# A change to a kernel

A Trainium2 kernel in Tile. Each change is traced through the code before it is run; then its result is given, and at the end why.

## The inputs

From the reference program:

~~~python
D_MODEL = 1024
BATCH = 1
SEQ = 1024
DEPTH = 1
CHUNK = 64
EPS = 1e-6
GDN_HEADS = 4
GDN_DK = 128
GDN_DV = 128
GDN_CONV = 4
ATT_HEADS = 8
ATT_DH = 64
ATT_BAND = 9
REL_CLIP = 128
D_FF = 2816
FFN_CONV = 3
KEY_A = GDN_HEADS * GDN_DK
VAL_A = GDN_HEADS * GDN_DV
WIDTH_B = ATT_HEADS * ATT_DH
IN_SIZES = (KEY_A, KEY_A, VAL_A, VAL_A, GDN_HEADS, GDN_HEADS,
            WIDTH_B, WIDTH_B, WIDTH_B, D_MODEL, D_MODEL)
IN_SPLITS = tuple(sum(IN_SIZES[:i + 1]) for i in range(len(IN_SIZES) - 1))
D_IN = sum(IN_SIZES)
CONV_A = 2 * KEY_A + VAL_A
kernel_name = "hybrid_gdn_bandattn_convffn"
_drawn_inputs = setup_inputs
def setup_inputs(seed: int = 0) -> dict:
    key = jax.random.key(seed)
    ks = jax.random.split(key, 20)
    f32 = jnp.float32
    nrm = lambda k, shape, s: jax.random.normal(k, shape, f32) * s
    gain = lambda k, shape: 1.0 + 0.02 * jax.random.normal(k, shape, f32)
    dt = jnp.exp(jax.random.uniform(ks[4], (DEPTH, GDN_HEADS), f32, np.log(1e-3), np.log(1e-1)))
    return {
        "x": nrm(ks[0], (BATCH, SEQ, D_MODEL), 1.0),
        "norm_mix_w": gain(ks[1], (DEPTH, D_MODEL)),
        "w_in": nrm(ks[2], (DEPTH, D_MODEL, D_IN), D_MODEL ** -0.5),
        "conv_qkv_w": nrm(ks[3], (DEPTH, GDN_CONV, CONV_A), GDN_CONV ** -0.5),
        "a_log": jnp.log(jax.random.uniform(ks[5], (DEPTH, GDN_HEADS), f32, 1.0, 16.0)),
        "dt_bias": dt + jnp.log(-jnp.expm1(-dt)),
        "gdn_norm_w": gain(ks[6], (DEPTH, GDN_DV)),
        "w_branch_a": nrm(ks[7], (DEPTH, VAL_A, D_MODEL), VAL_A ** -0.5),
        "w_branch_b": nrm(ks[8], (DEPTH, WIDTH_B, D_MODEL), WIDTH_B ** -0.5),
        "rel_bias": nrm(ks[9], (DEPTH, ATT_HEADS, 2 * REL_CLIP + 1), 0.5),
        "w_out": nrm(ks[10], (DEPTH, D_MODEL, D_MODEL), D_MODEL ** -0.5),
        "norm_ffn_w": gain(ks[11], (DEPTH, D_MODEL)),
        "w_up": nrm(ks[12], (DEPTH, D_MODEL, 2 * D_FF), D_MODEL ** -0.5),
        "conv_ffn_w": nrm(ks[13], (DEPTH, FFN_CONV, 2 * D_FF), FFN_CONV ** -0.5),
        "conv_ffn_b": nrm(ks[14], (DEPTH, 2 * D_FF), 0.02),
        "w_down": nrm(ks[15], (DEPTH, D_FF, D_MODEL), D_FF ** -0.5),
        "norm_final_w": gain(ks[16], (D_MODEL,)),
    }
def setup_inputs(seed=0):
    import zlib
    import numpy as np
    out = dict(_drawn_inputs(seed))
    spreads = {}
    factors = {'norm_mix_w': 4.481,
     'gdn_norm_w': 7.719,
     'norm_ffn_w': 13.458,
     'conv_ffn_b': 13.927,
     'norm_final_w': 8.202,
     'rel_bias': 3.069}
    for name, (base, spread) in spreads.items():
        noise = np.random.default_rng([zlib.crc32(name.encode()), seed]).standard_normal(out[name].shape)
        drawn = base * np.exp(spread * noise) if base else spread * noise
        out[name] = __import__('jax').numpy.asarray(drawn.astype(out[name].dtype))
    for name, factor in factors.items():
        out[name] = (out[name] * factor).astype(out[name].dtype)
    return out
~~~

## The kernel

This version passes the check below. Parts that the changes do not touch are left out, as marked.

~~~python
import itertools
import concourse.bass as bass
import concourse.tile as tile
from concourse import bass_utils, mybir
from concourse._compat import with_exitstack
from contextlib import ExitStack
F32 = mybir.dt.float32
F32R = mybir.dt.float32r
AF = mybir.ActivationFunctionType
ALU = mybir.AluOpType
AX = mybir.AxisListType
PSUM = bass.MemoryType.PSUM
DRAM = bass.MemoryType.DRAM
P = 128
D = 1024
KT = D // P
T = 1024
NT = T // P
HN = 512
CH = 64
GH = 4
AH = 8
FF = 2816
FT = FF // P
EPS = 1e-6
NEG = -1.0e30
# ... lines 27 to 29 left out
OUT = (0, 3, 5, 3, 8)
APP = (10, 10, 10, 2)
APK = (7, 4, 3, None)
QN = (7, 3, 4, 5)
PR0 = 1
GFILL = (4, 4, 5, 5, 4)
PRI = 4000
AHEAD = 2
BAND = 640
@with_exitstack
def hybrid_kernel(ctx: ExitStack, tc: tile.TileContext, a):
    nc = tc.nc
    last = {}
    def mm(*args, **kw):
        last["mm"] = nc.tensor.matmul(*args, **kw).ins
    def behind(key="mm"):
        return tc.issue_after(last[key])
    cst = ctx.enter_context(tc.tile_pool(name="cst", bufs=1))
    wst = ctx.enter_context(tc.tile_pool(name="wst", bufs=2))
    sml = ctx.enter_context(tc.tile_pool(name="sml", bufs=8))
    stg = ctx.enter_context(tc.tile_pool(name="stg", bufs=2))
    bigx = ExitStack()
    big = bigx.enter_context(tc.tile_pool(name="big", bufs=1))
    dp = ctx.enter_context(tc.tile_pool(name="dp", bufs=1, space=DRAM))
    BH = big.tile([P, KT, T], F32R, name="BH")
    BL = big.tile([P, KT, T], F32R, name="BL")
    ident = cst.tile([P, P], F32, name="ident")
    mhalf = cst.tile([P, 16], F32, name="mhalf")
    nc.vector.memset(mhalf, -0.5)
    ones = cst.tile([P, 1], F32, name="ones")
    nc.vector.memset(ones, 1.0)
    def rsqrt(out, in_):
        n = in_.shape[-1]
        nc.gpsimd.tensor_tensor(out=out, in0=in_, in1=mhalf[:, 0:n], op=ALU.pow)
    def split(src, hi, lo, eng=None):
        nc.scalar.copy(hi, src)
        (eng or nc.gpsimd).tensor_tensor(out=lo, in0=src, in1=hi.bitcast(F32), op=ALU.subtract)
    def load_w(src, eng=None):
        nk = src.shape[1]
        raw = wst.tile([P, nk, P], F32, tag="raw", name="wraw")
        nc.sync.dma_start(raw, src)
        hi = wst.tile([P, nk, P], F32R, tag="hi", name="whi")
        lo = wst.tile([P, nk, P], F32R, tag="lo", name="wlo")
        split(raw, hi, lo, eng)
        return hi, lo
    def proj_into(ps, w, xh, xl, nk, e):
        wh, wl = w
        s = slice(e * HN, (e + 1) * HN)
        for k in range(nk):
            mm(ps[:, s], wh[:, k, :], xh[:, k, s], start=k == 0, stop=False)
            mm(ps[:, s], wh[:, k, :], xl[:, k, s], start=False, stop=False)
            mm(ps[:, s], wl[:, k, :], xh[:, k, s], start=False, stop=k == nk - 1)
    def proj(pool, w, xh, xl, nk):
        wh, wl = w
        ps = pool.tile([P, T], F32, tag="mm", name="psproj")
        for k in range(nk):
            for w_, x_, st, sp in ((wh, xh, k == 0, False), (wh, xl, False, False), (wl, xh, False, k == nk - 1)):
                for e in range(2):
                    s = slice(e * HN, (e + 1) * HN)
                    mm(ps[:, s], w_[:, k, :], x_[:, k, s], start=st, stop=sp)
        return ps
    def xs(x, k, s):
        return x[k][:, s] if isinstance(x, list) else x[:, k, s]
    side = []
    at = {}
    def proj_half(w, xh, xl, nk, e, ps=None):
        wh, wl = w
        if ps is None:
            ps = psP.tile([P, HN], F32, tag="p", name="psph")
# ... lines 99 to 109 left out
    def norm_tile(t, xt, wb, pool, psum, tag):
        junk = pool.tile([P, D], F32, tag="nh", name="junk")
        ssq = sml.tile([P, 1], F32, tag="ssq", name="ssq")
        nc.scalar.activation(junk, xt, AF.Square, accum_out=ssq)
        ms = sml.tile([P, 1], F32, tag="ms", name="ms")
        nc.vector.tensor_scalar(out=ms, in0=ssq, scalar1=1.0 / D, scalar2=EPS, op0=ALU.mult, op1=ALU.add)
        rs = sml.tile([P, 1], F32, tag="rs", name="rs")
        rsqrt(rs, ms)
        ht = pool.tile([P, D], F32, tag="nh", name="ht")
        nc.vector.scalar_tensor_tensor(out=ht, in0=xt, scalar=rs, in1=wb, op0=ALU.mult, op1=ALU.mult)
        s = slice(t * P, (t + 1) * P)
        for e in range(2):
            ps = psum.tile([P, HN], F32, tag=tag, name="pst")
# ... lines 123 to 130 left out
    psP = psx.enter_context(tc.tile_pool(name="psP", bufs=2, space=PSUM))
    psy = ExitStack()
    psa = psy.enter_context(tc.tile_pool(name="psa", bufs=3, space=PSUM))
    psc = psy.enter_context(tc.tile_pool(name="psc", bufs=3, space=PSUM))
    dO = dp.tile([GH, P, T], F32, name="dO")
    dG = dp.tile([2 * KT, P, T], F32, name="dG")
    def gate(i):
        w = load_w(a["w_tiles"][4 * GH + 12 + i])
        gt = stg.tile([P, T], F32, tag="gt", name="gt")
        for e in range(2):
            ps, s = proj_half(w, BH, BL, KT, e)
            nc.vector.tensor_mul(gt[:, s], ps, rb[:, s])
            nc.scalar.activation(gt[:, s], gt[:, s], AF.Tanh, scale=0.5)
            if e == 0:
                yield
        nc.sync.dma_start(dG[i], gt)
        yield
    gates = itertools.chain.from_iterable(gate(i) for i in range(2 * KT))
    def weave(main, fill, n_main, n_fill):
        done = 0
        for i, _ in enumerate(main):
            while done * n_main < (i + 1) * n_fill:
                next(fill, None)
                done += 1
        for _ in fill:
            pass
    gx = ExitStack()
    gw = gx.enter_context(tc.tile_pool(name="gw", bufs=1, reuse_waits="tile"))
    gp = gx.enter_context(tc.tile_pool(name="gp", bufs=1, reuse_waits="tile"))
    gc = gx.enter_context(tc.tile_pool(name="gc", bufs=1, reuse_waits="tile"))
    gd = gx.enter_context(tc.tile_pool(name="gd", bufs=2, space=DRAM))
    ones2 = gc.tile([P, P], F32, name="ones2")
    nc.vector.memset(ones2, 1.0)
    prm = gc.tile([P, 129], F32, name="prm")
    nc.sync.dma_start(prm, a["prm"])
    nw = prm[:, 49:57]
    rb = cst.tile([P, T], F32, name="rb")
    ws = []
    def first_split(e, step, wk=None):
        s = slice(e * HN, (e + 1) * HN)
        for q in range(2):
            xT = gp.tile([P, 4, HN], F32, tag="WQ", name="xT", bufs=3)
# ... lines 173 to 182 left out
    def first_rms(e):
        s = slice(e * HN, (e + 1) * HN)
        psr = psa.tile([P, HN], F32, tag="a", name="psrb")
        for i in range(4):
            xt = gp.tile([P, D], F32, tag=("Kd", "U")[i % 2], name="xt", bufs=2)
            nc.sync.dma_start(xt, a["x"][(4 * e + i) * P:(4 * e + i + 1) * P, :])
            ssq = sml.tile([P, 1], F32, tag="ssq", name="ssq")
            nc.scalar.activation(xt, xt, AF.Square, accum_out=ssq)
            ms = sml.tile([P, 1], F32, tag="ms", name="ms")
            nc.vector.tensor_scalar(out=ms, in0=ssq, scalar1=1.0 / D, scalar2=EPS, op0=ALU.mult, op1=ALU.add)
            rs = sml.tile([P, 1], F32, tag="rs", name="rs")
            rsqrt(rs, ms)
            dg = gp.tile([P, P], F32, tag=("Zt", "tmp", "Z11", "B1")[i], name="dg")
# ... lines 196 to 198 left out
    wraw = wst.tile([P, KT, P], F32, tag="raw", name="wraw")
    whi = wst.tile([P, KT, P], F32R, tag="hi", name="whi")
    wlo = wst.tile([P, KT, P], F32R, tag="lo", name="wlo")
    def first_w(k0, k1):
        k = slice(k0, k1)
        nc.sync.dma_start(wraw[:, k], a["w_tiles"][GH][:, k])
        split(wraw[:, k], whi[:, k], wlo[:, k], nc.vector)
# ... lines 206 to 211 left out
    wba2 = gp.tile([P, KT, 32], F32R, tag="mb", name="wba2")
# ... lines 213 to 222 left out
    wraw, whi, wlo = (gw.tile([P, KT, P], dt, tag=tg, name="wv") for dt, tg in ((F32, "sq"), (F32R, "nKs"), (F32R, "Vs")))
# ... lines 224 to 228 left out
    cm = gp.tile([P, 640], F32, tag="O", name="cm")
# ... lines 230 to 232 left out
    cn = gc.tile([P, 384], F32, name="cn")
# ... lines 234 to 236 left out
    baf = gp.tile([P, T], F32, tag="zs", name="baf")
    def ba_half(e):
        s = slice(e * HN, (e + 1) * HN)
        psb = psc.tile([P, HN], F32, tag="c", name="psba")
        for k in range(KT):
            mm(psb[0:32], wba2[:, k, :], BH[:, k, s], start=k == 0, stop=False)
            mm(psb[0:32], wba2[:, k, :], BL[:, k, s], start=False, stop=k == KT - 1)
        nc.vector.tensor_mul(baf[0:32, s], psb[0:32], rb[0:32, s])
    fold = gc.tile([32, 8], F32, name="fold")
    nc.sync.dma_start(fold, a["fold"])
    def decays():
        psg = psa.tile([P, HN], F32, tag="a", name="psbat")
# ... lines 249 to 251 left out
        beta = gc.tile([P, NT, GH], F32, name="beta")
# ... lines 253 to 255 left out
        tt = gc.tile([P, NT, GH], F32, name="tt")
        nc.vector.tensor_tensor(out=tt, in0=bav[:, :, GH:8], in1=dtb.unsqueeze(1).broadcast_to([P, NT, GH]), op=ALU.add)
        mx = gc.tile([P, NT, GH], F32, name="mx")
        nc.vector.tensor_scalar_max(mx, tt, 0.0)
        na = gc.tile([P, NT, GH], F32, name="na")
        nc.vector.scalar_tensor_tensor(out=na, in0=mx, scalar=-2.0, in1=tt, op0=ALU.mult, op1=ALU.add)
        y = gc.tile([P, NT, GH], F32, name="y")
        nc.scalar.activation(y, na, AF.Exp)
        u1 = gc.tile([P, NT, GH], F32, name="u1")
        nc.vector.tensor_scalar_add(u1, y, 1.0)
        lnu = gc.tile([P, NT, GH], F32, name="lnu")
        nc.scalar.activation(lnu, u1, AF.Ln)
        dl = gc.tile([P, NT, GH], F32, name="dl")
        nc.vector.scalar_tensor_tensor(out=dl, in0=u1, scalar=-1.0, in1=y, op0=ALU.add, op1=ALU.subtract)
        ru = gc.tile([P, NT, GH], F32, name="ru")
# ... lines 271 to 274 left out
        g = gc.tile([P, NT, GH], F32, name="g")
        nc.vector.tensor_tensor(out=g, in0=lnu, in1=nea.unsqueeze(1).broadcast_to([P, NT, GH]), op=ALU.mult)
        ghi = gc.tile([P, NT, GH], F32R, name="ghi")
        glo = gc.tile([P, NT, GH], F32R, name="glo")
        split(g, ghi, glo)
        mleR = gc.tile([P, P], F32R, name="mleR")
        nc.scalar.copy(mleR, mle)
        mgtR = gc.tile([P, P], F32R, name="mgtR")
        nc.scalar.copy(mgtR, mgt)
        psd = psa.tile([P, HN], F32, tag="a", name="psdec")
# ... lines 285 to 287 left out
        eg = gc.tile([P, 5, NT, GH], F32, name="eg")
        nc.scalar.activation(eg.rearrange("p f n h -> p (f n h)"), psd[:, 0:160], AF.Exp)
        neg0 = gc.tile([P, NT, GH], F32, name="neg0")
        nc.vector.tensor_scalar_mul(neg0, eg[:, 0], -1.0)
        ngt64 = gc.tile([P, CH], F32, name="ngt64")
# ... lines 293 to 296 left out
    for i in range(2):
        t_ = gp.tile([P, NT, P], F32, name=f"ptA{i}")
        nc.gpsimd.memset(t_, 0.0)
        ptA.append(t_)
    for i in range(1):
        t_ = gp.tile([P, NT, P], F32, name=f"zt{i}")
        nc.gpsimd.memset(t_, 0.0)
        zts.append(t_)
    def bc3(ap, n):
        return ap.unsqueeze(2).broadcast_to([P, NT, n])
    def conv_silu(ti, out, w=None, ps0=None):
        w = w or load_w(a["w_tiles"][ti])
        tail = sml.tile([P, 4], F32, tag="tail", name="tail")
        for e in range(2):
            ps, s = proj_half(w, BH, BL, KT, e, ps0 and ps0(e))
            u = gw.tile([P, 4 + HN], F32, tag="u", name="u", bufs=2)
# ... lines 313 to 319 left out
            acc = gw.tile([P, HN], F32, tag="acc", name="acc", bufs=2)
# ... lines 321 to 324 left out
            th = gw.tile([P, HN], F32, tag="th", name="th", bufs=2)
# ... lines 326 to 332 left out
    def gdn_qkv(h, w=(None, None, None), ps0=None):
        WQ = gp.tile([P, NT, 256], F32, tag="WQ", name="WQ", bufs=3)
        kf = gw.tile([P, T], F32, tag="kf", name="kf")
        vf = gw.tile([P, T], F32, tag="vf", name="vf")
        return {"h": h, "WQ": WQ, "kf": kf, "vf": vf}, [
            conv_silu(GH + h, lambda e, s: kf[:, s], w[0]),
            conv_silu(h, lambda e, s: WQ[:, 4 * e:4 * e + 4, 64:192], w[1]),
            conv_silu(2 * GH + h, lambda e, s: vf[:, s], w[2], ps0)]
    def gdn_prep(c):
# ... lines 342 to 345 left out
        for m_, n_ in zip(m64, ("gs", "gi")):
            gh = gp.tile([P, NT, CH], F32R, tag="gmh", name=n_ + "h")
            gl = gp.tile([P, NT, CH], F32R, tag="gml", name=n_ + "l")
# ... lines 349 to 352 left out
        nKs = gw.tile([P, NT, P], F32, tag="nKs", name="nKs")
        Kd = gp.tile([P, NT, P], F32, tag="Kd", name="Kd", bufs=2)
        Vs = gw.tile([P, NT, P], F32, tag="Vs", name="Vs")
        ssk = gp.tile([P, NT], F32, tag="ssk", name="ssk", bufs=2)
        rk = gp.tile([P, NT], F32, tag="rk", name="rk", bufs=2)
        bv = gp.tile([P, NT], F32, tag="bv", name="bv", bufs=2)
        nb = gp.tile([P, NT], F32, tag="nb", name="nb", bufs=2)
        nks = gp.tile([P, NT], F32, tag="nks", name="nks", bufs=2)
        jk = gp.tile([P, P], F32, tag="jk", name="jk")
        pks = []
        for e in range(2):
            psk = psa.tile([P, HN], F32, tag="a", name="psk")
# ... lines 365 to 379 left out
    def gdn_prep2(c):
        h, WQ, kf, vf, nKs, Vs, nks, bv, nb, gms, m64 = (c[n] for n in ("h", "WQ", "kf", "vf", "nKs", "Vs", "nks", "bv", "nb", "gms", "m64"))
        for e in range(2):
            psv = psa.tile([P, HN], F32, tag="a", name="psv")
# ... lines 384 to 387 left out
        psd = psa.tile([P, HN], F32, tag="a", name="psd")
        mm(psd, mleR, gms[0][0], start=True, stop=False)
        mm(psd, mleR, gms[0][1], start=False, stop=True)
        decb = gp.tile([P, NT, CH], F32, tag="decb", name="decb")
        nc.scalar.activation(decb.rearrange("p n j -> p (n j)"), psd, AF.Exp)
        mb = gp.tile([P, NT, CH], F32, tag="mb", name="mb")
        nc.gpsimd.tensor_tensor(out=mb, in0=ngt64.unsqueeze(1).broadcast_to([P, NT, CH]), in1=bc3(nb, CH), op=ALU.mult)
        psd2 = psa.tile([P, HN], F32, tag="a", name="psd2")
        mm(psd2, mgtR, gms[1][0], start=True, stop=False)
        mm(psd2, mgtR, gms[1][1], start=False, stop=True)
        decT = gp.tile([P, NT, CH], F32, tag="decT", name="decT")
        nc.scalar.activation(decT.rearrange("p n j -> p (n j)"), psd2, AF.Exp)
        nc.vector.tensor_tensor(out=decT, in0=decT, in1=m64[1], op=ALU.mult)
        psG = psa.tile([P, HN], F32, tag="a", name="psG")
# ... lines 402 to 405 left out
        nL = gp.tile([P, NT, CH], F32, tag="nL", name="nL")
        nc.vector.tensor_tensor(out=nL, in0=psG.rearrange("p (n j) -> p n j", j=CH), in1=decb, op=ALU.mult)
        nc.gpsimd.tensor_tensor(out=nL, in0=nL, in1=mb, op=ALU.mult)
        dL = gd.tile([4, NT, 32, 32], F32, tag="dL", name="dL")
# ... lines 410 to 412 left out
        Lr = gp.tile([P, 32, 32], F32, tag="Lr", name="Lr")
        nc.sync.dma_start(Lr, bass.AP(tensor=dL.tensor, offset=dL.offset, ap=[[1024, 32], [0, 4], [1, 1024]]))
        c.update(decT=decT, nL=nL, Lr=Lr)
        psQ = psa.tile([P, HN], F32, tag="a", name="psQ")
# ... lines 417 to 429 left out
    def gdn_solve_start(c):
        Zt = gp.tile([P, 8, 32], F32, tag="Zt", name="Zt")
        tmp = gp.tile([P, 8, 32], F32, tag="tmp", name="tmp")
        nc.vector.tensor_copy(tmp, E8)
        nc.vector.tensor_copy(Zt[:, :, 0:1], E8[:, :, 0:1])
        c.update(Zt=Zt, tmp=tmp)
        solve_step(c, 1)
    def solve_step(c, i):
        Zt, tmp, Lr = c["Zt"], c["tmp"], c["Lr"]
        nc.vector.tensor_tensor(out=tmp[:, :, 0:i], in0=Zt[:, :, 0:i],
                                in1=Lr[:, i:i + 1, 0:i].broadcast_to([P, 8, i]), op=ALU.mult)
        nc.vector.tensor_reduce(out=Zt[:, :, i:i + 1], in_=tmp[:, :, 0:i + 1], axis=AX.X, op=ALU.add)
    def gdn_solve(c):
        for i in range(2, 32):
            solve_step(c, i)
        Zt = c["Zt"]
        dZ = gd.tile([4, NT, 32, 32], F32, tag="dZ", name="dZ")
        nc.sync.dma_start(bass.AP(tensor=dZ.tensor, offset=dZ.offset, ap=[[256, P], [1, 256]]),
                          Zt.rearrange("p a c -> p (a c)"))
        zt = zts[0]
        for b in range(4):
            r = slice(b * 32, (b + 1) * 32)
            nc.sync.dma_start(zt[r, :, r], dZ[b].rearrange("n a c -> a n c"))
    def gdn_apply(c):
        nL, zt = c["nL"], zts[0]
        Z11 = gp.tile([P, NT, 32], F32, tag="Z11", name="Z11")
        psx1 = psa.tile([P, HN], F32, tag="a", name="psB1")
        B1 = gp.tile([P, NT, 32], F32, tag="B1", name="B1")
        psx2 = psa.tile([P, HN], F32, tag="a", name="psZ21")
# ... lines 459 to 469 left out
        U = gp.tile([P, NT, P], F32, tag="U", name="U", bufs=2)
        for q in range(2):
            n = slice(4 * q, 4 * q + 4)
            psW = psa.tile([P, HN], F32, tag="a", name="psW")
# ... lines 474 to 478 left out
            psU = psa.tile([P, HN], F32, tag="a", name="psU")
# ... lines 480 to 483 left out
    def gdn_chain(c):
        h, WQ, U, Kd, pt = c["h"], c["WQ"], c["U"], c["Kd"], c["pt"]
        O = gp.tile([P, NT, P], F32, tag="O", name="O")
        c["O"] = O
        S = gp.tile([P, P], F32, tag="S", name="S", bufs=3)
        nc.vector.memset(S, 0.0)
        for p in range(NT):
            for e in range(2):
                r = slice(e * CH, (e + 1) * CH)
                rx = slice((1 - e) * CH, (2 - e) * CH)
                ps = psc.tile([P, P], F32, tag="c", name="psws")
# ... lines 495 to 497 left out
                ps2 = psc.tile([P, P], F32, tag="c", name="pss")
                mm(ps2, Kd[r, p, :], U[r, p, :], start=True, stop=True)
                S2 = gp.tile([P, P], F32, tag="S", name="S", bufs=3)
                last["dve"] = nc.vector.scalar_tensor_tensor(out=S2, in0=S, scalar=eg[:, 3 + e, p, h:h + 1], in1=ps2,
                                                             op0=ALU.mult, op1=ALU.add).ins
                S = S2
            ps3 = psc.tile([P, P], F32, tag="c", name="pso")
# ... lines 505 to 507 left out
    def gdn_z(c):
        h = c["h"]
        w = load_w(a["w_tiles"][3 * GH + h])
        zs = gp.tile([P, T], F32, tag="zs", name="zs")
        for e in range(2):
            ps, s = proj_half(w, BH, BL, KT, e)
            th = gw.tile([P, HN], F32, tag="th", name="zth", bufs=2)
            nc.vector.tensor_mul(zs[:, s], ps, rb[:, s])
            nc.scalar.activation(th, zs[:, s], AF.Tanh, scale=0.5)
            nc.vector.scalar_tensor_tensor(out=zs[:, s], in0=th, scalar=1.0, in1=zs[:, s], op0=ALU.add, op1=ALU.mult)
            yield
        c["zs"] = zs
    def gdn_qnorm(c):
        sqq = gw.tile([P, NT, P], F32, tag="sq", name="sqq")
        nc.scalar.activation(sqq, c["WQ"][:, :, 64:192], AF.Square)
        psn = psc.tile([P, 8], F32, tag="c", name="psn")
        for p in range(NT):
            side.append(lambda p=p: mm(psn[:, p:p + 1], sqq[:, p, :], ones, start=True, stop=True))
        c["psn"] = psn
    def gdn_qnorm2(c):
        psn = c["psn"]
        sx = gp.tile([P, NT], F32, tag="sx", name="sx", bufs=2)
        for e in range(2):
            nc.scalar.copy(sx[(1 - e) * CH:(2 - e) * CH], psn[e * CH:(e + 1) * CH])
        c["sx"] = sx
    def gdn_rms(c):
        O, sx = c["O"], c["sx"]
        sq = gp.tile([P, NT], F32, tag="sqo", name="sqo", bufs=2)
        jk = gp.tile([P, P], F32, tag="jk", name="jk")
# ... lines 537 to 539 left out
        m = gp.tile([P, NT], F32, tag="mo", name="mo", bufs=2)
        nc.vector.tensor_add(m, sq, sx)
        nc.vector.tensor_scalar_mul(m, m, 1.0 / 128.0)
        r = gp.tile([P, NT], F32, tag="ro", name="ro", bufs=2)
# ... lines 544 to 546 left out
    def gdn_out(c):
        h, O, zs = c["h"], c["O"], c["zs"]
        oaT = stg.tile([P, T], F32, tag="gt", name="oaT")
        for q in range(2):
            ps = psc.tile([P, HN], F32, tag="c", name="psoT")
# ... lines 552 to 561 left out
    c, steps = gdn_qkv(0, ws, lambda e: psc.tile([P, HN], F32, tag="c", name="psph"))
# ... lines 563 to 609 left out
                def apply(c=cs[h + 1]):
                    with tc.high_priority(offset=PRI), behind():
                        gdn_apply(c)
# ... lines 613 to 636 left out
    psS = psz.enter_context(tc.tile_pool(name="psS", bufs=2, space=PSUM, reuse_waits="tile"))
    psT = psz.enter_context(tc.tile_pool(name="psT", bufs=2, space=PSUM, reuse_waits="tile"))
    obx = ExitStack()
    obp2 = obx.enter_context(tc.tile_pool(name="obp2", bufs=1, side="right"))
    obT = obp2.tile([P, 4, T], F32, name="obT")
    ax = ExitStack()
    ap_ = ax.enter_context(tc.tile_pool(name="ap", bufs=1, reuse_waits="tile"))
    aq1 = ax.enter_context(tc.tile_pool(name="aq1", bufs=1, reuse_waits="tile"))
    aqx = ExitStack()
    aq0 = aqx.enter_context(tc.tile_pool(name="aq0", bufs=1, side="right", reuse_waits="tile"))
    PT = []
    for i in range(2):
        ph = ap_.tile([P, 6, 256], F32R, name=f"PTh{i}")
        pl = ap_.tile([P, 6, 256], F32R, name=f"PTl{i}")
# ... lines 651 to 655 left out
    def att_qkv(pr, c):
        c["pr"] = pr
        aq = (aq0, aq1)[pr % 2]
        Q = [aq.tile([P, T], F32R, tag=f"Q{j}", name=f"Q{j}") for j in range(2)]
        Kh = [aq.tile([P, T], F32R, tag=f"Kh{j}", name=f"Kh{j}") for j in range(2)]
        Kl = aq.tile([P, T], F32R, tag="Kl", name="Kl")
        V = aq.tile([P, NT, 256], F32R, tag="V", name="V")
        Vb = V.bitcast(F32)
        vT = [None, None]
        def scaled(w, e):
            ps, s = proj_half(w, BH, BL, KT, e)
            u = ap_.tile([P, HN], F32, tag="u", name="u", bufs=3)
            nc.vector.tensor_mul(u, ps, rb[:, s])
            return u, s
        def q_half(w, e):
            ps, s = scaled(w, e)
            for j in range(2):
                r = slice(j * 64, (j + 1) * 64)
                x = slice((1 - j) * 64, (2 - j) * 64)
                nc.scalar.activation(Q[j][r, s], ps[r], AF.Copy, scale=0.125)
                nc.vector.scalar_tensor_tensor(out=Q[j][x, s], in0=ps[r], scalar=0.125, in1=Q[j].bitcast(F32)[r, s],
                                               op0=ALU.mult, op1=ALU.subtract)
        def k_half(w, e):
            ps, s = scaled(w, e)
            for j in range(2):
                r = slice(j * 64, (j + 1) * 64)
                x = slice((1 - j) * 64, (2 - j) * 64)
                nc.scalar.copy(Kh[j][r, s], ps[r])
                nc.scalar.copy(Kh[j][x, s], ps[r])
                nc.vector.tensor_tensor(out=Kl[r, s], in0=ps[r], in1=Kh[j].bitcast(F32)[r, s], op=ALU.subtract)
        def v_half(e):
            ps = psP.tile([P, HN], F32, tag="p", name="psvt")
            for t in range(4):
                nc.tensor.transpose(out=ps[:, t * P:(t + 1) * P], in_=vT[e][:, t * P:(t + 1) * P],
                                    identity=ident)
            pv = ps.rearrange("p (n j d) -> p n j d", j=2, d=64)
            n = slice(4 * e, 4 * e + 4)
            for j in range(2):
                nc.scalar.copy(V[:, n, j * 192:j * 192 + 64], pv[:, :, j, :])
                nc.vector.tensor_tensor(out=V[:, n, 64 + j * 64:128 + j * 64], in0=pv[:, :, j, :],
                                        in1=Vb[:, n, j * 192:j * 192 + 64], op=ALU.subtract)
# ... lines 697 to 713 left out
    def att_head(c, j):
        pr = c["pr"]
        h = 2 * pr + j
        Q, Kh, Kl, V = c["Q"][j], c["Kh"][j], c["Kl"], c["V"]
        own = slice(j * 64, (j + 1) * 64)
        bias = ap_.tile([P, BAND], F32, tag="bias", name="bias", bufs=2)
# ... lines 720 to 722 left out
        def scores(t):
# ... lines 724 to 727 left out
            pss = psS.tile([P, T], F32, tag="s", name="pss")
# ... lines 729 to 736 left out
            Sb = ap_.tile([P, BAND], F32, tag="Sb", name="Sb", bufs=4)
            st_ = sml.tile([P, 4], F32, tag="ast", name="ast")
# ... lines 739 to 746 left out
        def weighted(t, Sb, nk, k0):
# ... lines 748 to 750 left out
            for i0 in range(0, nk, 3):
                m = min(3, nk - i0)
                psp = psT.tile([P, 384], F32, tag="t", name="psp")
# ... lines 754 to 761 left out
        def values(gq):
            ph, pl = PT[gq % 2]
            f = 6 - min(2 * gq + 2, 6)
            pso = psT.tile([P, 256], F32, tag="t", name="pso")
            for s in range(f, 6):
                v = V[:, 2 * gq - 4 + s, j * P:(j + 1) * P]
                mm(pso, v, ph[:, s, :], start=s == f, stop=False)
                mm(pso, v, pl[:, s, :], start=False, stop=s == 5)
            cor = ap_.tile([P, 256], F32, tag="cor", name="cor")
            oth = slice((1 - j) * 64, (2 - j) * 64)
            nc.scalar.copy(cor[own], pso[oth])
            nc.vector.tensor_add(obT[own, pr, gq * 256:(gq + 1) * 256], pso[own], cor[own])
# ... lines 774 to 778 left out
        def turn():
            w, x, v = todo.pop(0)
            w(x)
            if v:
                pv.append(v)
            elif pv:
                pv.pop(0)()
# ... lines 786 to 797 left out
    def load_oa(k, pool):
        oh.append(pool.tile([P, T], F32R, name=f"oh{k}"))
        ol.append(pool.tile([P, T], F32R, name=f"ol{k}"))
        oaT = stg.tile([P, T], F32, tag="gt", name="oaT")
        nc.sync.dma_start(oaT, dO[k])
        split(oaT, oh[k], ol[k], nc.vector)
    c = {}
    for _ in att_qkv(0, c):
        pass
    for pr in range(4):
        if pr == 3:
            aqx.close()
            mwa = mws.enter_context(tc.tile_pool(name="mwa", bufs=1, side="right", reuse_waits="tile"))
# ... lines 811 to 818 left out
    wo1 = wop.enter_context(tc.tile_pool(name="wo1", bufs=1, reuse_waits="tile"))
    def load_wout(k, pool):
        raw = wst.tile([P, KT, P], F32, tag="raw", name="woraw")
        nc.sync.dma_start(raw.rearrange("p k c -> p (k c)"), a["w_out"][k * P:(k + 1) * P, :])
        hi = pool.tile([P, D], F32R, name=f"woh{k}")
        lo = pool.tile([P, D], F32R, name=f"wol{k}")
        split(raw.rearrange("p k c -> p (k c)"), hi, lo, nc.vector)
        return hi, lo
    mwx = ExitStack()
    mw = mwx.enter_context(tc.tile_pool(name="mw", bufs=1, reuse_waits="tile"))
    gtp = mwx.enter_context(tc.tile_pool(name="gtp", bufs=4, reuse_waits="tile"))
    load_oa(3, mw)
    bh = [mw.tile([P, T], F32R, name=f"bh{k}") for k in range(4)]
    bl = [mw.tile([P, T], F32R, name=f"bl{k}") for k in range(4)]
# ... lines 833 to 835 left out
    for o in range(KT):
        wa = load_w(a["w_ba_t"][o])
        wb_ = load_w(a["w_bb_t"][o])
        for e in range(2):
            ta = gtp.tile([P, HN], F32, tag="gt", name="ta")
            nc.sync.dma_start(ta, dG[o][:, e * HN:(e + 1) * HN])
            tb = gtp.tile([P, HN], F32, tag="gt", name="tb")
# ... lines 843 to 854 left out
    stp = ctx.enter_context(tc.tile_pool(name="stp", bufs=1, side="right", reuse_waits="tile"))
    xox = ExitStack()
    xo = xox.enter_context(tc.tile_pool(name="xo", bufs=1, side="right", reuse_waits="tile"))
    XT = [[xo.tile([P, 4, HN], F32R, name=f"XT{n}{x}") for x in "hl"] for n in (1, 2, 3)]
    wo2 = wop.enter_context(tc.tile_pool(name="wo2", bufs=1, reuse_waits="tile"))
# ... lines 860 to 863 left out
    psF = ctx.enter_context(tc.tile_pool(name="psF", bufs=8, space=PSUM, reuse_waits="tile"))
    h0, h1 = slice(0, HN), slice(HN, T)
    k0, k1 = slice(0, 4), slice(4, 8)
    dX = dp.tile([NT, P, D], F32, name="dX")
    nc.sync.dma_start(rb, a["norm_ffn_w"].partition_broadcast(P))
    def ps_tile(name):
        return psF.tile([P, HN], F32, tag="mm", name=name)
    def out_tile(t):
        xt = stg.tile([P, D], F32, tag="gt", name="xt2")
        nc.sync.dma_start(xt, a["x"][t * P:(t + 1) * P, :])
        s = slice(t * P, (t + 1) * P)
        for es in (h0, h1):
            ps = ps_tile("psout")
            for k in range(KT):
                for l_, i, st_, sp in ((BH, 0, k == 0, False), (BH, 1, False, False), (BL, 0, False, k == KT - 1)):
                    mm(ps, l_[:, k, s], wout[k][i][:, es], start=st_, stop=sp)
            nc.vector.scalar_tensor_tensor(out=xt[:, es], in0=ps, scalar=0.5, in1=xt[:, es], op0=ALU.mult, op1=ALU.add)
        nc.sync.dma_start(dX[t], xt)
        return xt
    hfs = {}
    def norm_operands_(t, xt, pool, tag):
        ht = pool.tile([P, D], F32, tag=tag, name="ht", bufs=4 if tag == "y" else 2)
        ssq = sml.tile([P, 1], F32, tag="ssq", name="ssq")
        nc.scalar.activation(ht, xt, AF.Square, accum_out=ssq)
        ms = sml.tile([P, 1], F32, tag="ms", name="ms")
        nc.vector.tensor_scalar(out=ms, in0=ssq, scalar1=1.0 / D, scalar2=EPS, op0=ALU.mult, op1=ALU.add)
        rs = sml.tile([P, 1], F32, tag="rs", name="rs")
# ... lines 891 to 901 left out
        if t < 4:
            hf = wst.tile([P, KT, P], F32, tag="lo", name="hf")
# ... lines 904 to 912 left out
        tf = pool.tile([P, KT, P], F32, tag=tag, name="tf", bufs=4 if tag == "y" else 2)
# ... lines 914 to 925 left out
    def norm_operands(t, xt, pool, tag, by_steps=False):
        steps = norm_operands_(t, xt, pool, tag)
        if by_steps:
            return steps
        for _ in steps:
            pass
    Xb = {"B11": (BH[:, k0, h0], BL[:, k0, h0]), "B21": (BH[:, k1, h0], BL[:, k1, h0]),
          "B22": (BH[:, k1, h1], BL[:, k1, h1]), "T4": (BH[:, k0, h1], BL[:, k0, h1])}
    for i, n in enumerate(("T1", "T2", "T3")):
        Xb[n] = (XT[i][0], XT[i][1])
    def up_load(n, q=None):
        pool, tag = (fw, "raw2") if n % 2 else (wst, "raw")
        raw = []
        for i in (fs[n], FT + fs[n]):
            r = pool.tile([P, KT, P], F32, tag=tag, name="wraw", bufs=2)
            (q or nc.sync).dma_start(r, a["w_up"][i])
            raw.append(r)
        return {"raw": raw}
    def up_gates(o, act, eng, pool=None):
        if pool:
            gh, gl = (pool.tile([P, KT, P], F32R, tag="y", name=n_, bufs=4) for n_ in ("gh", "gl"))
        else:
            gh, gl = (wst.tile([P, KT, P], F32R, tag=t_, name=n_) for t_, n_ in (("hi", "gh"), ("lo", "gl")))
        o.update(A11=(gh[:, k0], gl[:, k0]), A12=(gh[:, k1], gl[:, k1]))
        for i, ks in enumerate((k0, k1)):
            if pool or not i:
                c_ = ks if pool else slice(0, KT)
                act.copy(gh[:, c_], o["raw"][0][:, c_])
            eng.tensor_tensor(out=gl[:, ks], in0=o["raw"][0][:, ks], in1=gh.bitcast(F32)[:, ks], op=ALU.subtract)
            yield
    def up_operands(o, act, eng):
        g, u = o["raw"]
        a11, a12, a21, a22 = g[:, k0], g[:, k1], u[:, k0], u[:, k1]
        tt = eng.tensor_tensor
        def high(name, src):
            hi = fw.tile([P, 4, P], F32R, tag="oh", name="oh", bufs=10)
            lo = fw.tile([P, 4, P], F32R, tag="ol", name="ol", bufs=10)
            act.copy(hi, src)
            o[name] = (hi, lo)
        def low(name, src):
            hi, lo = o[name]
            tt(out=lo, in0=src, in1=hi.bitcast(F32), op=ALU.subtract)
# ... lines 968 to 971 left out
        next(gates, None)
        yield
        high("S3", a11)
        yield
        high("S1", a21)
        low("S1", a21)
        tt(out=a21, in0=a22, in1=a11, op=ALU.subtract)
        low("S3", a11)
        yield
        high("S2", a21)
        low("S2", a21)
        tt(out=a12, in0=a12, in1=a21, op=ALU.subtract)
        yield
        high("A22", a22)
        low("A22", a22)
        yield
        high("S4", a12)
        low("S4", a12)
        yield
    def up_mm(ps, w, x, start):
        (wh, wl), (xh, xl) = w, Xb[x]
        kw = {"skip_group_check": not start}
        for k in range(4):
            i = nc.tensor.matmul(ps, wh[:, k], xh[:, k], start=start and k == 0, stop=False, **kw)
            if k == 0:
                tc.keep_in_program_order(i)
            mm(ps, wh[:, k], xl[:, k], start=False, stop=False, **kw)
            mm(ps, wl[:, k], xh[:, k], start=False, stop=k == 3, **kw)
    class Pinned:
        def __init__(self, eng):
            self.eng = eng
        def __getattr__(self, name):
            f = getattr(self.eng, name)
            return lambda *args, **kw: tc.keep_in_program_order(f(*args, **kw))
    V, S, G, Q = Pinned(nc.vector), Pinned(nc.scalar), Pinned(nc.gpsimd), Pinned(nc.sync)
    cf = stp.tile([P, 2 * FT, 3], F32, name="cf", bufs=1)
    nc.sync.dma_start(cf, a["conv_ffn"])
    nc.vector.tensor_scalar_mul(cf[:, 0:FT, :], cf[:, 0:FT, :], 0.5)
    bf = stp.tile([P, 2 * FT], F32, name="bf", bufs=1)
    nc.sync.dma_start(bf, a["conv_ffn_b"])
    nc.vector.tensor_scalar_mul(bf[:, 0:FT], bf[:, 0:FT], 0.5)
    class Pair:
        def __init__(self, n, o):
            self.f, self.o = fs[n], o
        def P1(self):
            self.pa = ps_tile("pa")
            up_mm(self.pa, self.o["A11"], "B11", True)
        def keep(self, act):
            self.p1 = stp.tile([P, HN], F32, tag="p1", name="p1", bufs=2)
            act.copy(self.p1, self.pa)
        def P2(self, alone=False):
            if alone:
                self.pa = ps_tile("pa")
            up_mm(self.pa, self.o["A12"], "B21", alone)
        def sum_pa(self):
            V.tensor_tensor(out=self.pa, in0=self.pa, in1=self.p1, op=ALU.add)
        def P5(self):
            self.pc = ps_tile("pc")
            up_mm(self.pc, self.o["S1"], "T1", True)
        def sum_q(self):
            self.q = stp.tile([P, HN], F32, tag="q", name="q", bufs=2)
            V.tensor_tensor(out=self.q, in0=self.pc, in1=self.p1, op=ALU.add)
        def P6(self):
            self.pb = ps_tile("pb")
            up_mm(self.pb, self.o["S2"], "T2", True)
        def sum_pc(self):
            V.tensor_tensor(out=self.pc, in0=self.pb, in1=self.q, op=ALU.add)
        def P7(self):
            up_mm(self.pb, self.o["S3"], "T3", False)
        def sum_pd(self):
            self.pd = ps_tile("pd")
            V.tensor_tensor(out=self.pd, in0=self.pb, in1=self.q, op=ALU.add)
        def P3(self):
            up_mm(self.pc, self.o["S4"], "B22", False)
        def P4(self):
            up_mm(self.pb, self.o["A22"], "T4", False)
        def sum_pb(self):
            V.tensor_tensor(out=self.pb, in0=self.pb, in1=self.p1, op=ALU.add)
        def first_tap(self, i, y, ps, e):
            S.activation(y[:, e * HN:(e + 1) * HN], ps, AF.Identity, scale=cf[:, i, 2:3], bias=bf[:, i:i + 1])
        def taps(self, i, y, ps, e):
            for d in (1, 2):
                o = e * HN + d
                V.scalar_tensor_tensor(out=y[:, o:o + HN - d], in0=ps[:, 0:HN - d], scalar=cf[:, i, 2 - d:3 - d],
                                       in1=y[:, o:o + HN - d], op0=ALU.mult, op1=ALU.add)
        def border(self, i, y, ps):
            for d in (1, 2):
                V.scalar_tensor_tensor(out=y[:, HN:HN + d], in0=ps[:, HN - d:HN], scalar=cf[:, i, 2 - d:3 - d],
                                       in1=y[:, HN:HN + d], op0=ALU.mult, op1=ALU.add)
        def gate_a(self):
            self.yg = stg.tile([P, T], F32, tag="gt", name="yg")
            self.first_tap(self.f, self.yg, self.pa, 0)
            self.taps(self.f, self.yg, self.pa, 0)
        def gate_c(self):
            self.first_tap(self.f, self.yg, self.pc, 1)
        def gate_c2(self):
            self.border(self.f, self.yg, self.pa)
            self.taps(self.f, self.yg, self.pc, 1)
        def tanh(self):
            self.th = stg.tile([P, T], F32, tag="gt", name="thf")
            S.activation(self.th, self.yg, AF.Tanh)
        def gate(self):
            V.scalar_tensor_tensor(out=self.yg, in0=self.th, scalar=1.0, in1=self.yg, op0=ALU.add, op1=ALU.mult)
        def up_d(self):
            self.yu = fw.tile([P, T], F32, tag="y", name="yu", bufs=4)
            self.first_tap(FT + self.f, self.yu, self.pd, 1)
        def up_d2(self):
            self.taps(FT + self.f, self.yu, self.pd, 1)
        def up_b(self):
            self.first_tap(FT + self.f, self.yu, self.pb, 0)
            self.taps(FT + self.f, self.yu, self.pb, 0)
            self.border(FT + self.f, self.yu, self.pb)
        def mul(self):
            V.tensor_mul(self.yu, self.yg, self.yu)
    order = [t for i in range(4) for t in (i, i + 4)]
    FH = FT // 2
    fs = [f for i in range(FH) for f in (i, i + FH)]
    dA = dp.tile([7, FH, P, HN], F32, name="dA")
# ... lines 1090 to 1100 left out
    fw = fx.enter_context(tc.tile_pool(name="fw", bufs=1, reuse_waits="tile"))
# ... lines 1102 to 1110 left out
    for _ in up_gates(o1, S, V, fw):
        pass
    prs[1].P1()
    hf = hfs.pop(3)
    tf = fw.tile([P, KT, P], F32, tag="y", name="tf", bufs=4)
    s, c = slice(T - P, T), slice(HN - P, HN)
    def sub(out, x, y):
        V.tensor_tensor(out=out, in0=x, in1=y, op=ALU.subtract)
    def vsplit(src, hi, lo):
        S.copy(hi, src)
        sub(lo, src, hi.bitcast(F32))
# ... lines 1122 to 1135 left out
    for _ in steps:
        pass
    steps = up_operands(o1, S, G)
    for _ in range(3):
        next(steps)
    def a_stores(y0, y1, i):
        Q.dma_start(dA[0, i], y0[:, h0])
        Q.dma_start(dA[1:3, i].rearrange("s p t -> p s t"), y1.rearrange("p (s t) -> p s t", s=2))
    def a_sums(y0, y1, i):
        V.tensor_tensor(out=y1[:, h1], in0=y0[:, h1], in1=y1[:, h1], op=ALU.add)
        yield
        V.tensor_tensor(out=y0[:, h1], in0=y0[:, h0], in1=y0[:, h1], op=ALU.subtract)
        V.tensor_tensor(out=y0[:, h0], in0=y1[:, h1], in1=y0[:, h0], op=ALU.subtract)
        V.tensor_tensor(out=y1[:, h0], in0=y1[:, h0], in1=y0[:, h0], op=ALU.subtract)
        Q.dma_start(dA[3:5, i].rearrange("s p t -> p s t"), y0.rearrange("p (s t) -> p s t", s=2))
        Q.dma_start(dA[5:7, i].rearrange("s p t -> p s t"), y1.rearrange("p (s t) -> p s t", s=2))
# ... lines 1152 to 1172 left out
    p.gate_c2()
    p.tanh()
    p.P4()
    for _ in steps:
        pass
    nxt = up_load(2, Q)
    steps = up_operands(nxt, S, G)
    next(steps)
    p.sum_pb()
    p.gate()
    next(steps)
    r.P7()
# ... lines 1185 to 1191 left out
    for _ in steps:
        pass
    ys.append(p.yu)
    after = up_load(3, Q)
    sums = iter(())
    for n in range(2, FT):
        p, o = r, nxt
        r = Pair(n, o)
        more = n + 1 < FT
        nxt = after
        steps = up_operands(nxt, S, G) if more else iter(())
# ... lines 1203 to 1209 left out
        next(steps, None)
        p.tanh()
        r.P6()
        r.sum_q()
        p.gate()
        next(sums, None)
        next(steps, None)
        p.P4()
        r.sum_pc()
        next(sums, None)
        r.P2()
        next(steps, None)
# ... lines 1222 to 1227 left out
        next(steps, None)
        if n + 2 < FT:
            after = up_load(n + 2, Q)
        ys.append(p.yu)
        if len(ys) == 2:
            a_stores(*ys, p.f - FH)
            sums = a_sums(*ys, p.f - FH)
            ys = []
        r.sum_pd()
# ... lines 1237 to 1242 left out
    fr = ctx.enter_context(tc.tile_pool(name="fr", bufs=1, side="right", reuse_waits="tile"))
    ring = {}
    whs = [fr.tile([P, HN], F32R, name=f"wdh{i}") for i in range(5)]
    wls = [fr.tile([P, HN], F32R, name=f"wdl{i}") for i in range(5)]
    W11 = [fr.tile([P, HN], F32, tag=f"W11_{f}", name=f"W11_{f}") for f in range(FH)]
    W12, W22, W21 = [], [], []
    NS = len(plan) * FH
    def w_src(name, f):
        r, c = {"W11": (f, 0), "W12": (f, 1), "W22": (FH + f, 1), "W21": (FH + f, 0)}[name]
        return a["w_down"][r * P:(r + 1) * P, c * HN:(c + 1) * HN]
    def a_load(k):
        raw = wst.tile([P, 2, HN], F32, tag="raw", name="araw")
        for j in range(min(2, NS - 2 * k)):
            pi, f = divmod(2 * k + j, FH)
            Q.dma_start(raw[:, j], dA[plan[pi][1], f])
        ring[k] = raw
    opa, opw = {}, {}
    def w_block(s):
        q, f = plan[s // FH][0], s % FH
        return {"P1": W11, "P3": W22, "P7": W22, "P2": W21}.get(q, W12)[f]
    def w_sum(s):
        q, f = plan[s // FH][0], s % FH
        x = {"P5": lambda: (W12[f], W11[f]),
             "P6": lambda: (W22[f], W12[f]),
             "P7": lambda: (W12[f], W11[f]),
             "P4": lambda: (W21[f], W12[f])}
        if q in x:
            x, y = x[q]()
            V.tensor_tensor(out=w_block(s), in0=x, in1=y, op=ALU.subtract)
    def prep(k):
        n = min(2, NS - 2 * k)
        raw = ring.pop(k)
        if n == 2:
            ah = wst.tile([P, 2, HN], F32R, tag="hi", name="ah")
            al = wst.tile([P, 2, HN], F32R, tag="lo", name="al")
        else:
            ah = fr.tile([P, 1, HN], F32R, tag="W11_0", name="ah")
            al = fr.tile([P, 1, HN], F32R, tag="W11_1", name="al")
        S.copy(ah[:, 0:n], raw[:, 0:n])
        (V if k % 2 and plan[2 * k // FH][0] in ("P5", "P6", "P7", "P4") else G).tensor_tensor(
            out=al[:, 0:n], in0=raw[:, 0:n], in1=ah.bitcast(F32)[:, 0:n], op=ALU.subtract)
        for s in range(2 * k + 2, min(2 * k + 4, NS)):
            w_sum(s)
        for j in range(n):
            s = 2 * k + j
            w, wh = w_block(s), whs[s % 5]
            S.copy(wh, w)
        for j in range(n):
            s = 2 * k + j
            w, wh, wl = w_block(s), whs[s % 5], wls[s % 5]
            V.tensor_tensor(out=wl, in0=w, in1=wh.bitcast(F32), op=ALU.subtract)
            opa[s] = (ah, al, j)
            opw[s] = (wh, wl)
    def down_mm(ps, s, t, start, stop, es=slice(0, HN), **kw):
        ah, al, j = opa[s]
        wh, wl = opw[s]
        ts = slice(t * P, (t + 1) * P)
        mm(ps, ah[:, j, ts], wh[:, es], start=start, stop=False, **kw)
        mm(ps, ah[:, j, ts], wl[:, es], start=False, stop=False, **kw)
        i = nc.tensor.matmul(ps, al[:, j, ts], wh[:, es], start=False, stop=stop, **kw)
        return i
    acc = [None, None]
    evac = []
    def evacuate(i, th_, dh, u):
        v = x2[4 * th_ + i][:, dh * HN:(dh + 1) * HN]
        V.tensor_tensor(out=v, in0=u, in1=v, op=ALU.add)
    def down_step(s):
        pi, f = divmod(s, FH)
        q, ai, ac, first, dest = plan[pi]
        if f == 0 and first:
            acc[ac] = [ps_tile("psd") for _ in range(4)]
        for t in range(4):
            i = down_mm(acc[ac][t], s, t, first and f == 0, f == FH - 1 or (q == "P4" and f == FH - 4),
                        skip_group_check=not first)
            if t == 0:
                tc.keep_in_program_order(i)
        if f == FH - 1:
            evac.extend((i, th_, dh, acc[ac][i]) for th_, dh in dest for i in range(4))
# ... lines 1321 to 1336 left out
    down_step(1)
    p.tanh()
    p.gate()
    prep(2)
    p.up_b()
    p.mul()
    a_load(3)
    a_stores(ys[0], p.yu, FH - 1)
    a_load(4)
    down_step(2)
    down_step(3)
    prep(3)
    for _ in a_sums(ys[0], p.yu, FH - 1):
        pass
    fx.close()
    bigx.close()
    fd = ctx.enter_context(tc.tile_pool(name="fd", bufs=1, reuse_waits="tile"))
    W12.extend(fd.tile([P, HN], F32, name=f"W12_{f}") for f in range(FH))
    x2 = [fd.tile([P, D], F32, name=f"x2_{t}") for t in range(NT)]
    W22.extend(fd.tile([P, HN], F32, name=f"W22_{f}") for f in range(FH))
    W21.extend(fd.tile([P, HN], F32, name=f"W21_{f}") for f in range(FH))
    wn = fd.tile([P, D], F32, name="wn")
# ... lines 1359 to 1369 left out
    def final(t, ssqs):
        ms = sml.tile([P, 1], F32, tag="ms", name="msf")
        V.tensor_scalar(out=ms, in0=ssqs[0], scalar1=1.0 / D, scalar2=EPS, op0=ALU.mult, op1=ALU.add)
        for i, q_ in enumerate(ssqs[1:]):
            m2 = fd.tile([P, 1], F32, tag=f"ms{i}", name="msf", bufs=4)
            V.scalar_tensor_tensor(out=m2, in0=q_, scalar=1.0 / D, in1=ms, op0=ALU.mult, op1=ALU.add)
            ms = m2
        rs = sml.tile([P, 1], F32, tag="rs", name="rsf")
        G.tensor_tensor(out=rs, in0=ms, in1=mhalf[:, 0:1], op=ALU.pow)
        return rs
    s0s, ots = [], []
    jk = fd.tile([P, D], F32, name="jk")
    def early_steps():
        for t in range(4, NT):
            s0 = fd.tile([P, 1], F32, tag="ssq0", name="ssqf", bufs=4)
            S.activation(jk[:, h1], x2[t][:, h1], AF.Square, accum_out=s0)
            s0s.append(s0)
            ot = fd.tile([P, D], F32, tag="ot2", name="ot", bufs=4)
            G.tensor_mul(ot[:, h1], x2[t][:, h1], wn[:, h1])
            ots.append(ot)
            yield
    def norm_steps():
        ssq, rs = {}, {}
        for i in range(6):
            if i < 4:
                ssq[i] = sml.tile([P, 1], F32, tag="ssq", name="ssqf")
# ... lines 1396 to 1398 left out
            if i >= 2:
                t = i - 2
                ot = fd.tile([P, D], F32, tag="ot", name="ot", bufs=2)
                V.scalar_tensor_tensor(out=ot, in0=x2[t], scalar=rs[t], in1=wn, op0=ALU.mult, op1=ALU.mult)
                Q.dma_start(a["out"][t * P:(t + 1) * P, :], ot)
            yield
    normed = iter(())
    TAIL = NS - 3
# ... lines 1407 to 1417 left out
        for _ in range(min(3, len(evac))):
# ... lines 1419 to 1423 left out
        for _ in range(2):
# ... lines 1425 to 1427 left out
    for _ in normed:
        pass
    t = NT - 1
    V.tensor_tensor(out=x2[t][:, h0], in0=acc[0][3], in1=x2[t][:, h0], op=ALU.add)
    def finish(i, rs):
        t, ot = 4 + i, ots[i]
        S.activation(ot[:, h1], ot[:, h1], AF.Copy, scale=rs)
        V.scalar_tensor_tensor(out=ot[:, h0], in0=x2[t][:, h0], scalar=rs, in1=wn[:, h0], op0=ALU.mult, op1=ALU.mult)
        for e in (h1, h0):
            Q.dma_start(a["out"][t * P:(t + 1) * P, e], ot[:, e])
    ssqs = [[s0] for s0 in s0s]
    rss = {}
    for i in range(4):
        t = 4 + i
        for ci, es in enumerate((h0,) if i < 3 else (slice(0, 256), slice(256, HN))):
# ... lines 1443 to 1447 left out
            s1 = fd.tile([P, 1], F32, tag=f"ssq1{ci}", name="ssqf", bufs=4)
# ... lines 1449 to 1462 left out
    def col_tiles(w):
        k, n = w.shape
        return np.ascontiguousarray(w.reshape(k // P, P, n // P, P).transpose(2, 1, 0, 3))
# ... lines 1466 to 1489 left out
    gt = same & (i[:, None] > i[None, :])
# ... lines 1491 to 1498 left out
def kernel(**inputs):
    import concourse.bacc as bacc
    nc = bacc.Bacc("TRN2", target_bir_lowering=False, num_devices=1,
                   dynamic_dma_scratch_size=1024)
    arrays = layout(inputs)
    a = {n: nc.dram_tensor(n, v.shape, mybir.dt.from_np(v.dtype), kind="ExternalInput").ap() for n, v in arrays.items()}
    a["out"] = nc.dram_tensor("out_0_dram", (T, D), F32, kind="ExternalOutput").ap()
    with tile.TileContext(nc) as tc:
        hybrid_kernel(tc, a)
    r = bass_utils.run_bass_kernel_spmd(nc, [arrays], core_ids=[0])
    return r.results[0]["out_0_dram"].reshape(1, T, D)
~~~

## The check

Each version is built for the chip and then run in the instruction-level simulator with its race detector on. The run must end, and the outputs must be finite and agree with the reference within bounds. A version can fail by a data race, a semaphore race, a deadlock, NaN or inf, wrong values, a read of memory that it has not written, or a refusal by the build. The simulator fills memory that was never written with NaN and refuses most reads of bytes that still belong to an earlier tile. Tile gives a tile its slot at its first write; tiles of one tag take their slots in the order in which the code first writes them, while other ready work may be reordered; a deadlock over slots is found when the kernel is built.

## Change 1, to the kernel above

~~~diff
--- before.py
+++ after.py
@@ -1004,10 +1004,10 @@
             f = getattr(self.eng, name)
             return lambda *args, **kw: tc.keep_in_program_order(f(*args, **kw))
     V, S, G, Q = Pinned(nc.vector), Pinned(nc.scalar), Pinned(nc.gpsimd), Pinned(nc.sync)
-    cf = stp.tile([P, 2 * FT, 3], F32, name="cf", bufs=1)
+    cb = stp.tile([P, 256], F32, name="cb", bufs=1)
+    cf, bf = cb[:, 0:6 * FT].rearrange("p (f j) -> p f j", j=3), cb[:, 6 * FT:8 * FT]
     nc.sync.dma_start(cf, a["conv_ffn"])
     nc.vector.tensor_scalar_mul(cf[:, 0:FT, :], cf[:, 0:FT, :], 0.5)
-    bf = stp.tile([P, 2 * FT], F32, name="bf", bufs=1)
     nc.sync.dma_start(bf, a["conv_ffn_b"])
     nc.vector.tensor_scalar_mul(bf[:, 0:FT], bf[:, 0:FT], 0.5)
     class Pair:
@@ -1067,11 +1067,14 @@
         def gate_c2(self):
             self.border(self.f, self.yg, self.pa)
             self.taps(self.f, self.yg, self.pc, 1)
+        def halves(self):
+            return ((self.pa, h0), (self.pc, h1))
         def tanh(self):
-            self.th = stg.tile([P, T], F32, tag="gt", name="thf")
-            S.activation(self.th, self.yg, AF.Tanh)
+            for ps, e in self.halves():
+                S.activation(ps, self.yg[:, e], AF.Tanh)
         def gate(self):
-            V.scalar_tensor_tensor(out=self.yg, in0=self.th, scalar=1.0, in1=self.yg, op0=ALU.add, op1=ALU.mult)
+            for ps, e in self.halves():
+                V.scalar_tensor_tensor(out=ps, in0=ps, scalar=1.0, in1=self.yg[:, e], op0=ALU.add, op1=ALU.mult)
         def up_d(self):
             self.yu = fw.tile([P, T], F32, tag="y", name="yu", bufs=4)
             self.first_tap(FT + self.f, self.yu, self.pd, 1)
@@ -1082,7 +1085,8 @@
             self.taps(FT + self.f, self.yu, self.pb, 0)
             self.border(FT + self.f, self.yu, self.pb)
         def mul(self):
-            V.tensor_mul(self.yu, self.yg, self.yu)
+            for ps, e in self.halves():
+                V.tensor_tensor(out=self.yu[:, e], in0=ps, in1=self.yu[:, e], op=ALU.mult)
     order = [t for i in range(4) for t in (i, i + 4)]
     FH = FT // 2
     fs = [f for i in range(FH) for f in (i, i + FH)]
@@ -1145,7 +1149,9 @@
         V.tensor_tensor(out=y1[:, h1], in0=y0[:, h1], in1=y1[:, h1], op=ALU.add)
         yield
         V.tensor_tensor(out=y0[:, h1], in0=y0[:, h0], in1=y0[:, h1], op=ALU.subtract)
+        yield
         V.tensor_tensor(out=y0[:, h0], in0=y1[:, h1], in1=y0[:, h0], op=ALU.subtract)
+        yield
         V.tensor_tensor(out=y1[:, h0], in0=y1[:, h0], in1=y0[:, h0], op=ALU.subtract)
         Q.dma_start(dA[3:5, i].rearrange("s p t -> p s t"), y0.rearrange("p (s t) -> p s t", s=2))
         Q.dma_start(dA[5:7, i].rearrange("s p t -> p s t"), y1.rearrange("p (s t) -> p s t", s=2))
@@ -1207,11 +1213,11 @@
         r.P5()
         r.keep(S)
         p.gate_c2()
+        p.tanh()
         next(steps, None)
-        p.tanh()
+        p.gate()
         r.P6()
         r.sum_q()
-        p.gate()
         next(sums, None)
         next(steps, None)
         p.P4()
@@ -1340,6 +1346,8 @@
     prep(2)
     p.up_b()
     p.mul()
+    for _ in sums:
+        pass
     a_load(3)
     a_stores(ys[0], p.yu, FH - 1)
     a_load(4)
~~~

### Trace

**Step 1. The diff, hunk by hunk.**
- `cf`/`bf`: two `stp` tiles become views of one `cb` [P, 256] F32.
- `halves`, `tanh`, `gate`: the tanh result and the gate product move from `stg` tag "gt" to the PSUM tiles `pa` and `pc`.
- `mul`: reads those PSUM halves and writes `yu` by halves.
- `a_sums`: one yield becomes three.
- Loop body: `p.tanh()` moves ahead of a `next(steps, None)`, and `p.gate()` ahead of `r.P6()`.
- Tail: `for _ in sums: pass` is added after `p.mul()`.

**Step 2. The constants tile.** With FT = 22, `6 * FT` = 132 and `8 * FT` = 176. `cb[:, 0:132]` regrouped with j=3 is [P, 44, 3], the old `cf` shape. `cb[:, 132:176]` is [P, 44], the old `bf` shape. The largest index is `FT + f` = 43, inside both. Columns 176 to 255 are never written; does anything printed read them? Every printed use goes through `cf` or `bf`, so no. The ranges are disjoint, and each DMA precedes its scaling in program order, so the dependencies are tracked as before. Size goes from 528 + 176 = 704 bytes to 1024 per partition, growth of 320 bytes. The total cannot be formed from the printed lines, and the growth is small.

**Step 3. Operand legality.** The activation reads `yg` in SBUF and writes F32 to PSUM. `gate` reads `ps` (PSUM) and `yg` (SBUF) and writes `ps`. `mul` reads `ps` (PSUM) and `yu` (SBUF) and writes SBUF. The Trainium skill (PSUM) allows a VectorE instruction only one tensor input from PSUM and wants 4-byte PSUM writes; each instruction has exactly one such input, and all are F32. Each half is [P, 512], one 2 KiB bank. In-place `out=ps, in0=ps` has identical patterns, without a shifted overlap. GpSimd is not involved. `h0` and `h1` are the function's slices 0:512 and 512:1024, visible from the methods.

**Step 4. Are `pa` and `pc` dead when tanh overwrites them?** Readers of `pa` are `keep`, `sum_pa`, `gate_a` and `border` in `gate_c2`. Readers of `pc` are `sum_q`, `gate_c` and `taps` in `gate_c2`; `sum_pc` and `P3` write it. `sum_pd` reads `pb` and `q`, and `up_b` reads `pb`, so neither needs `pa` or `pc`. In the loop `p.gate_c2()` directly precedes `p.tanh()`, and in the opening `p.gate_c2(); p.tanh()` stand together. After that, `P4` and `sum_pb` touch `pb` only. The ScalarE write after the VectorE reads of the same tile is a tracked write-after-read, with same-bank accesses serialized. The tail's `gate_c2` is left out; only `p.tanh()` is visible there. No printed line after `tanh` reads the old sums.

**Step 5. Does an accumulating matmul land on the overwritten banks?** A later pair opens its tiles with `P1`, `P5` or `P6`, all `start=True`, and `pd` is written by VectorE alone. `down_step` starts its `psd` tiles with `first and f == 0`. No matmul adds onto a tanh value.

**Step 6. Eight PSUM slots with longer lives.** `pa` and `pc` now live until `mul`. Middle trip n = 10: p is pair 9 with `pa, pc, pb, pd`; r is pair 10, opening `pa, pc, pb` while p is live. That makes seven. `r.sum_pd()` stands after `ys.append(p.yu)`; the call of `p.mul` is in left-out lines, but `yu` must be multiplied before `a_stores` consumes it. Even counting `pd` alongside, the total is eight. The next pair's `pa` takes a slot of pair 9, whose `mul` came one trip earlier. At the tail, pair 21 holds four, and `down_step(0)` opens four `psd` in the slots of pair 20, finished in trip 21. The next set of accumulators comes at s = 11 or later, after `p.mul()`. In the opening, `P2(alone=True)` would add a `pa`, but the earlier one is released after `keep`; those calls are left out and are not guessed at.

**Step 7. Engine order with pinned calls.** ScalarE: `r.keep`, `p.tanh`, then operand copies. VectorE: `gate_c2`, `gate`, `sum_q`. Tanh waits for `gate_c2`; gate waits for tanh; `sum_q` queues after gate and needs `P5` and `keep`, both before it. No wait points to a later instruction, so the move costs time at most. Tag "gt" now carries only `yg` here: two slots, with `yg(n)` last read in `gate`, now earlier than before.

**Step 8. Do four `next(sums)` calls fit?** Three yields need four calls: the fourth runs `y1[h0]` and both DMAs. The body prints two calls per trip. `sums` is made at the end of n = 2 (yu0, yu1); trip 3 does the first two, trip 4 the third and fourth, both before that trip's reassignment at `len(ys) == 2`. Any calls in left-out lines would only finish sooner. The arithmetic order is unchanged, and `y1[h1]` and the others are overwritten after the tracked `a_stores` DMA reads.

**Step 9. Slots of tag "y", four.** yu0 and yu1 are held until the fourth call in trip 4; yu2 and yu3 take the other two. yu4 opens after `r.sum_pd` of trip 4 at the earliest, since `up_d` reads `pd`, hence after the fourth call. Its ScalarE write waits for stores issued earlier, which closes without a cycle.

**Step 10. The last trip.** n = 20 makes `sums` for yu18 and yu19 (i = 9). Trip 21 gives two calls; two remain. `for _ in sums: pass` runs them after `p.mul()`. Slots then hold yu18 to yu21, exactly four; yu17 was freed in trip 20. Are the late `dA[3:7, 9]` stores ahead of their loads? f = 9 of the first plan entry is s = 9, loaded by `a_load(4)`, which comes after the drain; loads 0 to 2 reach only f = 5. The final `a_sums` and `fx.close()` come later still.

**Step 11. Weighing.** The riskiest new access is the ScalarE write of tanh over `pa`/`pc`; it is closed by `p.gate_c2()` holding the last reads before `p.tanh()`, and for slots by `mul` ending before the second-next pair opens. The drain closes the unfinished sums. What remains is the unseen opening order and the unformed SBUF total. The forecast is a pass.

Verdict before the run: it passes the check (chance of passing: 84 in 100).

### Result

The version passed the check. It also gave the right result on a Trainium2 chip.

## Why change 1 passed

A near version produced NaN or inf:

~~~text
NonfiniteError: dA_7963 has 65536 nan elements, 100%
~~~

From that version to this one:

~~~diff
--- before.py
+++ after.py
@@ -1347,4 +1347,6 @@
     p.up_b()
     p.mul()
+    for _ in sums:
+        pass
     a_load(3)
     a_stores(ys[0], p.yu, FH - 1)
~~~

The place that could most easily have broken is the end of `a_sums`. With three yields it needs four `next(sums)` calls; with one yield it needed two. A trip of the loop prints two calls, so the sums of one pair of tiles now take two trips. The sums made in trip n = 20 (i = 9) get only trip 21's two calls. Still undone are the third step and the fourth, which issues `Q.dma_start(dA[3:5, i]...)` and `Q.dma_start(dA[5:7, i]...)`.

`for _ in sums: pass` after `p.mul()` runs them, ahead of `a_load(3)` and `a_load(4)`. The tail's own `a_sums(ys[0], p.yu, FH - 1)` covers only i = 10.

The near version lacks just that loop, and its run reports 65536 NaN elements, 100%, in `dA_7963`. That count is 128 × 512, one whole `dA[slot, f]` plane. Likely it is one of `dA[3:7, 9]`, never stored and read by `a_load`; the message does not name the slot. The deciding rule comes from the code, that a generator left unfinished emits nothing more, and from the checker, which fills unwritten memory with NaN. In the kernel before the change, one yield and two calls in trip 21 finished the same sums.

The trace in hindsight. Steps 8 and 10 decided it: four calls needed, two in trip 21, "two remain", and the drain runs them before the `a_load` that reaches f = 9. Recounted: `a_load(4)` covers s = 8 and 9, loads 0 to 2 end at s = 5, and yu17 is indeed free after trip 20.



Step 6 rested on left-out lines for where `p.mul` is called and for the opening's order, step 4 for the tail's `gate_c2`, and step 10 for `plan`. The pass settles those PSUM slot doubts and the unformed SBUF total for this build. The near version's NaN supports step 8's count, in that no left-out call finishes the sums.

To carry over. When a change adds yields to a generator that other code advances by hand, recount the `next` calls for the last one made, and find the line that runs its remaining steps before their stores are read.
